# A change to a kernel

A Trainium2 kernel in Tile. Each change is traced through the code before it is run; then its result is given, and at the end why.

## The reference

~~~python
import math
import jax, jax.numpy as jnp
from jax import lax
import numpy as np
D_MODEL = 1024
BATCH = 1
SEQ = 2048
DEPTH = 1
GLA_HEADS = 4
GLA_DK = 64
GLA_DV = 128
GLA_QK_WIDTH = GLA_HEADS * GLA_DK
GLA_WIDTH = GLA_HEADS * GLA_DV
GATE_RANK = 16
GATE_NORMALIZER = 16.0
CHUNK = 64
CONV_WIDTH = D_MODEL // 2
CONV_GROUPS = 8
CONV_K = 3
MIX_WIDTH = GLA_WIDTH + CONV_WIDTH
D_FF = int(math.ceil(8 * D_MODEL / 3 / 256) * 256)
NORM_EPS = 1e-6
COL_Q = GLA_QK_WIDTH
COL_K = GLA_QK_WIDTH
COL_V = GLA_WIDTH
COL_G = GLA_WIDTH
COL_A = GATE_RANK
COL_CB = CONV_WIDTH
COL_CC = CONV_WIDTH
COL_CH = CONV_WIDTH
IN_COLS = COL_Q + COL_K + COL_V + COL_G + COL_A + COL_CB + COL_CC + COL_CH
kernel_name = "hymba_gla_shortconv_block"
def rmsnorm(x, g):
    xf = x.astype(jnp.float32)
    y = xf * lax.rsqrt(jnp.mean(xf * xf, axis=-1, keepdims=True) + NORM_EPS)
    return (y * g.astype(jnp.float32)).astype(x.dtype)
def gla_chunked(q, k, v, log_a):
    bsz, seq, heads, dk = q.shape
    dv = v.shape[-1]
    n_chunks = seq // CHUNK
    def to_chunks(t):
        return t.astype(jnp.float32).reshape(bsz, n_chunks, CHUNK, heads, t.shape[-1]).transpose(1, 0, 3, 2, 4)
    q, k, v, log_a = to_chunks(q), to_chunks(k), to_chunks(v), to_chunks(log_a)
    b = jnp.cumsum(log_a, axis=-2)
    b_last = b[..., -1:, :]
    q_i = q * jnp.exp(b)
    k_i = k * jnp.exp(-b)
    k_s = k * jnp.exp(b_last - b)
    causal = jnp.tril(jnp.ones((CHUNK, CHUNK), dtype=bool))
    scores = jnp.einsum('nbhck,nbhsk->nbhcs', q_i, k_i)
    scores = jnp.where(causal, scores, 0.0)
    o_intra = jnp.einsum('nbhcs,nbhsv->nbhcv', scores, v)
    chunk_kv = jnp.einsum('nbhsk,nbhsv->nbhkv', k_s, v)
    chunk_decay = jnp.exp(b_last[..., 0, :])
    def step(state, inp):
        dec, kv_c = inp
        return dec[..., None] * state + kv_c, state
    state0 = jnp.zeros((bsz, heads, dk, dv), jnp.float32)
    _, state_prev = lax.scan(step, state0, (chunk_decay, chunk_kv))
    o_inter = jnp.einsum('nbhck,nbhkv->nbhcv', q_i, state_prev)
    o = o_intra + o_inter
    return o.transpose(1, 0, 3, 2, 4).reshape(bsz, seq, heads, dv)
def causal_depthwise_conv(u, w):
    seq = u.shape[1]
    u_pad = jnp.pad(u, ((0, 0), (CONV_K - 1, 0), (0, 0)))
    y = w[0] * u_pad[:, 0:seq]
    for j in range(1, CONV_K):
        y = y + w[j] * u_pad[:, j:j + seq]
    return y
def setup_inputs(seed: int = 0) -> dict:
    key = jax.random.key(seed)
    ks = jax.random.split(key, 16)
    f32 = jnp.float32
    n = lambda k, shape, scale: (jax.random.normal(k, shape, f32) * scale)
    return {
        "x": n(ks[0], (BATCH, SEQ, D_MODEL), 1.0),
        "norm1_g": 1.0 + n(ks[1], (DEPTH, D_MODEL), 0.02),
        "w_in": n(ks[2], (DEPTH, D_MODEL, IN_COLS), D_MODEL ** -0.5),
        "w_gate_up": n(ks[3], (DEPTH, GATE_RANK, GLA_QK_WIDTH), GATE_RANK ** -0.5),
        "b_gate": n(ks[4], (DEPTH, GLA_QK_WIDTH), 0.01),
        "gla_norm_g": 1.0 + n(ks[5], (DEPTH, GLA_DV), 0.02),
        "conv_w": n(ks[6], (DEPTH, CONV_K, CONV_WIDTH), CONV_K ** -0.5),
        "w_out": n(ks[7], (DEPTH, MIX_WIDTH, D_MODEL), MIX_WIDTH ** -0.5),
        "norm2_g": 1.0 + n(ks[8], (DEPTH, D_MODEL), 0.02),
        "w_ffn_gate": n(ks[9], (DEPTH, D_MODEL, D_FF), D_MODEL ** -0.5),
        "w_ffn_up": n(ks[10], (DEPTH, D_MODEL, D_FF), D_MODEL ** -0.5),
        "w_ffn_down": n(ks[11], (DEPTH, D_FF, D_MODEL), D_FF ** -0.5),
        "norm_f_g": 1.0 + n(ks[12], (D_MODEL,), 0.02),
    }
def reference(x, norm1_g, w_in, w_gate_up, b_gate, gla_norm_g, conv_w, w_out,
              norm2_g, w_ffn_gate, w_ffn_up, w_ffn_down, norm_f_g):
    bsz, seq, _ = x.shape
    splits = np.cumsum([COL_Q, COL_K, COL_V, COL_G, COL_A, COL_CB, COL_CC])
    for l in range(DEPTH):
        h = rmsnorm(x, norm1_g[l])
        proj = h @ w_in[l]
        p_q, p_k, p_v, p_g, p_a, c_b, c_c, c_h = jnp.split(proj, splits, axis=-1)
        q = p_q.reshape(bsz, seq, GLA_HEADS, GLA_DK) * (GLA_DK ** -0.5)
        k = p_k.reshape(bsz, seq, GLA_HEADS, GLA_DK)
        v = p_v.reshape(bsz, seq, GLA_HEADS, GLA_DV)
        gate_logits = (p_a @ w_gate_up[l] + b_gate[l]).astype(jnp.float32)
        log_a = (jax.nn.log_sigmoid(gate_logits) / GATE_NORMALIZER).reshape(bsz, seq, GLA_HEADS, GLA_DK)
        o = gla_chunked(q, k, v, log_a)
        o = rmsnorm(o, gla_norm_g[l]).astype(x.dtype)
        o = o * jax.nn.silu(p_g.reshape(bsz, seq, GLA_HEADS, GLA_DV))
        o_gla = o.reshape(bsz, seq, GLA_WIDTH)
        u = c_c * c_h
        o_conv = c_b * causal_depthwise_conv(u, conv_w[l])
        mixed = jnp.concatenate([o_gla, o_conv], axis=-1) @ w_out[l]
        x = x + mixed
        h2 = rmsnorm(x, norm2_g[l])
        ffn = (jax.nn.silu(h2 @ w_ffn_gate[l]) * (h2 @ w_ffn_up[l])) @ w_ffn_down[l]
        x = x + ffn
    return rmsnorm(x, norm_f_g)
_drawn_inputs = setup_inputs
def setup_inputs(seed=0):
    import zlib
    import numpy as np
    out = dict(_drawn_inputs(seed))
    spreads = {}
    factors = {'b_gate': 8.0, 'gla_norm_g': 6.834, 'norm2_g': 4.98, 'norm_f_g': 2.887}
    for name, (base, spread) in spreads.items():
        noise = np.random.default_rng([zlib.crc32(name.encode()), seed]).standard_normal(out[name].shape)
        drawn = base * np.exp(spread * noise) if base else spread * noise
        out[name] = __import__('jax').numpy.asarray(drawn.astype(out[name].dtype))
    for name, factor in factors.items():
        out[name] = (out[name] * factor).astype(out[name].dtype)
    return out
~~~

## The kernel

This version passes the check below. Parts that the changes do not touch are left out, as marked.

~~~python
from contextlib import ExitStack, contextmanager
from collections import deque
from functools import partial
from itertools import chain
import concourse.bass as bass
import concourse.tile as tile
from concourse import mybir
from concourse._compat import with_exitstack
from concourse.masks import make_identity
F32 = mybir.dt.float32
F32R = mybir.dt.float32r
U32 = mybir.dt.uint32
I32 = mybir.dt.int32
AF = mybir.ActivationFunctionType
ALU = mybir.AluOpType
PSUM = bass.MemoryType.PSUM
DRAM = bass.MemoryType.DRAM
P = 128
D = 1024
SEQ = 2048
PB = 512
NB = SEQ // PB
KD = D // P
PT = PB // P
HEADS = 4
DFF = 2816
NF = DFF // P
# ... lines 28 to 33 stand in the diff
    ("S3", "T3"), ("S4", "B22"), ("A22", "T4"),
]
LATER = ("B21", "T3", "B22", "T4")
WHOLE = ("T3", "B22", "T4")
C_G1, C_G2, C_GF, C_BG, C_GN, C_CW = 0, 8, 16, 24, 26, 27
N_SMALL = 39
@with_exitstack
def tile_hymba_block(ctx, tc, x, xt, win, wa, wgu, wout, wffn, wdown, wdown_first, small, out):
    nc = tc.nc
    act, dve, pool, pe = nc.scalar, nc.vector, nc.gpsimd, nc.tensor
    def pool_of(name, bufs, **kw):
        return ctx.enter_context(tc.tile_pool(name=name, bufs=bufs, **kw))
    const = pool_of("const", 1)
    opp = pool_of("opp", 28)
    rawp = pool_of("rawp", 2)
    wqp = pool_of("wqp", 4)
    tp = pool_of("tp", 9)
    tiny = pool_of("tiny", 2)
    ps = pool_of("ps", 8, space=PSUM)
    dram = pool_of("dram", 1, space=DRAM)
    mixing = ExitStack()
    mixer = mixing.enter_context(tc.tile_pool(name="mixer", bufs=1))
    mtiny = mixing.enter_context(tc.tile_pool(name="mtiny", bufs=2))
    bx = [mixing.enter_context(tc.tile_pool(name="bx", bufs=11)), None]
    ident = const.tile([P, P], F32, name="ident")
    make_identity(nc, ident)
    ones = const.tile([P, P], F32, name="ones")
    dve.memset(ones[:], 1.0)
    mask = mixer.tile([P, 2, P], F32, name="mask")
    dve.memset(mask[:], 1.0)
    pool.affine_select(
        out=mask[:], in_=mask[:], compare_op=ALU.is_ge, fill=0.0, base=0,
        pattern=[[0, 2], [1, P]], channel_multiplier=-1,
    )
    one_t = ones[:, 0:1]
    eps = const.tile([P, 1], F32, name="eps")
    dve.memset(eps[:], EPS)
    sml = const.tile([P, N_SMALL], F32, name="sml")
    nc.sync.dma_start(sml[:], small)
    minus_bg = const.tile([P, 2], F32, name="minus_bg")
    dve.tensor_scalar(minus_bg[:], sml[:, C_BG : C_BG + 2], -1.0, None, ALU.mult)
    wgu_sb = mixer.tile([96, 256], F32R, name="wgu_sb")
    wa_sb = mixer.tile([P, 23 * 32], F32R, name="wa_sb")
    dve.memset(wa_sb[:].bitcast(F32), 0.0)
    scores = mixer.tile([P, HEADS, P], F32, name="scores")
    dve.memset(scores[:], 0.0)
    carry = mixer.tile([P, 2, P], F32, name="carry")
    state = [mixer.tile([P, P], F32, name=f"state{i}") for i in range(2)]
    halo = mixer.tile([P, 4, 2], F32, name="halo")
    dve.memset(halo[:], 0.0)
    def scratch(name, n):
        return [
            [dram.tile([P, PB], F32, name=f"{name}{b}_{i}") for i in range(n)] for b in range(NB)
        ]
    def made_ahead(name, n):
        return dram.tile([P, PB] if n in WHOLE else [P, 2, PB], F32, name=name)
    s_kq, s_d, s_v, s_g = scratch("sk", 4), scratch("sd", 2), scratch("sv", 4), scratch("sg", 4)
    s_x1 = scratch("sx", KD)
    s_mix = [
        [dram.tile([P, PB] if b < 2 else [P, 2, PB], F32, name=f"sm{b}_{k}") for k in range(4)]
        for b in range(NB)
    ]
    s_conv = {n: [made_ahead(f"sc{n}_{k}", n) for k in range(2)] for _, n in PRODUCTS}
    s_gla = [dram.tile([P, HEADS, 2, PB], F32, name=f"sgla{b}") for b in range(NB)]
    s_act = [
        [
            {
                n: made_ahead(f"sa{half}_{m}_{n}", n)
                for n in ("B11", "B12", "B21", "B22", "T1", "T2", "T3", "T4")
            }
            for m in range(NF // 2)
        ]
        for half in range(2)
    ]
    s_h2 = {n: [dram.tile([P, PB], F32, name=f"sf{n}_{k}") for k in range(4)] for n in LATER}
    s_h2p = {
        n: [made_ahead(f"sh{n}_{k}", n) for k in range(4)] for _, n in PRODUCTS
    }
    s_h1 = {
        n: [made_ahead(f"si{n}_{k}", n) for k in range(4)] for _, n in PRODUCTS
# ... lines 114 to 127 left out
    last_out = []
    unit_splits, unsplit, held, last_plus, with_marks = [], [], [], [], []
    all_plus = []
# ... lines 131 to 144 left out
    def split_in_order(src, hi, lo, gain=None):
# ... lines 146 to 149 left out
        if gain is None:
            late.append(lambda: dve.tensor_tensor(lo, src, top, ALU.subtract))
        else:
            late.append(
# ... lines 154 to 166 left out
    def newton(y, v, l, y0):
        dve.tensor_tensor(l, y0, y0, ALU.mult)
        dve.scalar_tensor_tensor(l, l, -0.5, v, ALU.mult, ALU.mult)
        dve.scalar_tensor_tensor(y, l, 1.5, y0, ALU.add, ALU.mult)
# ... lines 171 to 176 left out
    def position_rstd(n, rbs, *sums):
        s, rb = bank("rs"), bank("rb_ps")
        tot, v, l = [s[:, i * PT : (i + 1) * PT] for i in range(3)]
        y = tiny.tile([P, PT], F32, name="py", tag="py")[:]
        for t in range(PT):
            for i, ssq in enumerate(sums):
# ... lines 183 to 186 left out
        dve.tensor_scalar(v, tot, 1.0 / n, EPS, ALU.mult, ALU.add)
# ... lines 188 to 195 left out
        rbs.append(rb)
    def rsqrt_by_exponent(v, l, y):
        li = l.bitcast(I32)
        dve.tensor_scalar(li, v.bitcast(I32), 1, None, ALU.arith_shift_right)
        dve.tensor_scalar(y.bitcast(I32), li, -1, 0x5F3759DF, ALU.mult, ALU.add)
        for _ in range(3):
            dve.tensor_tensor(l, v, y, ALU.mult)
            dve.scalar_tensor_tensor(l, l, -0.5, y, ALU.mult, ALU.mult)
            dve.scalar_tensor_tensor(y, l, 1.5, y, ALU.add, ALU.mult)
    last_rep = []
    def finish_rstd(v, tot, n, rb=None):
# ... lines 207 to 209 left out
        dve.tensor_scalar(v[:], tot[:], 1.0 / n, EPS, ALU.mult, ALU.add)
        newton((v if rb is None else rb)[:], v[:], l[:], y0[:])
    background = []
    pace, ahead, hurry, steady, hasty = [0], [], [], [], []
    def step():
        while background:
            try:
                next(background[0])
                return
            except StopIteration:
                background.pop(0)
# ... lines 221 to 239 left out
    def unhurried():
        hurry.clear()
        steady.append(True)
# ... lines 243 to 246 left out
    def hastened(steps, n):
        hasty.append(True)
        for i, _ in enumerate(steps):
            if i == n:
                hasty.clear()
            yield
    def h1_paced():
        with_marks.append(True)
# ... lines 255 to 257 left out
    def drain_background(until=lambda: False):
        while background and not until():
# ... lines 260 to 266 left out
    def combine(src, g, rb, put):
        order = [kj for k in range(4) for kj in ((k, 0), (k, 1), (k + 4, 1), (k + 4, 0))]
        ahead, made = deque(), deque()
        def fetch():
            if order:
# ... lines 272 to 274 left out
                ahead.append((k, j, h))
        def quad():
            k, j, h = ahead.popleft()
            fetch()
            with behind(last_plus if with_marks else []):
                return scaled(col(g + k), rb[j], h)
        def keep(*args):
            made.append(args)
            if not with_marks:
                put(*made.popleft())
        def kept():
            while made:
                with behind(last_out + last_plus):
                    put(*made.popleft())
        def subtract(y, a, b):
            with behind(last_plus if with_marks else []):
# ... lines 291 to 325 left out
    def weight_quarter(src):
# ... lines 327 to 330 left out
        else:
            h = wqp.tile([P, 2, PB], F32R, name="wq", tag="wq")
            if n == PB // 2:
                halves.append(h[:, :, n:])
# ... lines 335 to 341 left out
    def raw_weights(src):
# ... lines 343 to 345 left out
        raw_loads.append(load(raw, src))
        return raw
    def unit_weights(src, raw=None, between=()):
# ... lines 349 to 366 left out
        mix(s1, a21, a22, ALU.add)
# ... lines 368 to 383 left out
    def weights_in_step(src, w, after):
# ... lines 385 to 388 left out
        with behind([all_plus[-after]]):
            dve.tensor_tensor(s1, a21, a22, ALU.add)
# ... lines 391 to 395 left out
        with behind(last_out + last_plus):
# ... lines 397 to 399 left out
        with behind(last_out + last_plus):
            w["S4"] = weight_quarter(a12)
        yield
        with behind(last_out + last_plus):
            w["A22"] = weight_quarter(a22)
        yield
    def product_step(o, w, op, k, first):
        n = len(op)
        c = slice(k * P, (k + 1) * P)
        wh, wl = w[:, 0, c], w[:, 1, c]
        xh, xl = op[k][:, 0, :], op[k][:, 1, :]
        pe.matmul(o[:], wh, xh, start=first and k == 0, stop=False, skip_group_check=True)
        pe.matmul(o[:], wh, xl, start=False, stop=False, skip_group_check=True)
        return pe.matmul(o[:], wl, xh, start=False, stop=k == n - 1, skip_group_check=True)
    def unit(src, ops, into=None, onto=None, raw=None, between=(), rest=None, after=None):
# ... lines 415 to 433 left out
        def plus(t, o):
            if ordered:
                queued(dve, lambda: dve.tensor_tensor(t[:], o[:], t[:], ALU.add))
            else:
                with behind(held if rest is not None else []):
                    last_plus[:] = [dve.tensor_tensor(t[:], o[:], t[:], ALU.add)]
                    all_plus.extend(last_plus)
# ... lines 441 to 444 left out
        def copied(name, o, at):
            if onto is not None:
                return plus(onto[at], o)
            t = tt(name) if into is None else into[at]
            last_out[:] = [act.activation(t[:], o[:], AF.Copy)]
# ... lines 450 to 482 left out
    def due(n):
        for o in undivided.pop(n, ()):
            with behind(last_out):
# ... lines 486 to 497 left out
    def row_stats(b):
        ssq = mtiny.tile([P, PT, 2], F32, name="ssq", tag="ssq")
        def fetch(t):
            xs = [bt("xn") for _ in range(2)]
            for e, xn in enumerate(xs):
# ... lines 503 to 507 left out
        for t in range(PT):
# ... lines 509 to 511 left out
            with behind(last_out + held):
                for e, xn in enumerate(xs):
                    act.activation(xn[:], xn[:], AF.Square, accum_out=ssq[:, t, e : e + 1])
            yield
        dve.tensor_tensor(ssq[:, :, 0], ssq[:, :, 0], ssq[:, :, 1], ALU.add)
        squares[b] = ssq
    def rows_rstd(ssq, rb):
        v, l, y = [mtiny.tile([P, PT], F32, name=n, tag=n) for n in ("msq", "rl", "ry")]
        dve.tensor_scalar(v[:], ssq, 1.0 / D, EPS, ALU.mult, ALU.add)
# ... lines 521 to 525 left out
        rb.append(bank("rb_ps"))
# ... lines 527 to 530 left out
    def opening():
# ... lines 532 to 547 left out
        for k in range(KD):
# ... lines 549 to 569 left out
        for k in range(KD):
# ... lines 571 to 579 left out
        ordered.append(True)
# ... lines 581 to 606 left out
        def estimate(b):
            v, l, y = [mtiny.tile([P, PT], F32, name=n, tag=n) for n in ("msq", "rl", "ry")]
            s = squares[b]
            if b == 0:
                queued(
                    dve, lambda: dve.tensor_tensor(s[:, :, 0], s[:, :, 0], s[:, :, 1], ALU.add)
                )
            queued(
                dve,
                lambda: dve.tensor_scalar(v[:], s[:, :, 0], 1.0 / D, EPS, ALU.mult, ALU.add),
# ... lines 617 to 620 left out
        def spread(v, l, y):
            for f in (
                lambda: dve.tensor_tensor(l[:], y[:], y[:], ALU.mult),
                lambda: dve.scalar_tensor_tensor(l[:], l[:], -0.5, v[:], ALU.mult, ALU.mult),
                lambda: dve.scalar_tensor_tensor(v[:], l[:], 1.5, y[:], ALU.add, ALU.mult),
# ... lines 626 to 651 left out
        ops = no_operands()
        def final(n, k, y):
            p = opp.tile([P, 2, PB], F32R, name="op", tag="op")
            ops.setdefault(n, []).append(p)
# ... lines 656 to 671 left out
        def column(u, j, r, k):
# ... lines 673 to 676 left out
            return step3(o[u, j, r], w[u, n], k, p, k == 0, k == KD - 1)
# ... lines 678 to 684 left out
        in_psum = [(k, 0) for k in range(4, KD)]
# ... lines 686 to 722 left out
        with behind([done]):
            for k in range(6, KD):
# ... lines 725 to 730 left out
        for k in range(4, KD):
# ... lines 732 to 734 left out
        with behind([mark]):
            for k in range(KD):
# ... lines 737 to 751 left out
        with behind([done]):
            for k in range(2, KD):
# ... lines 754 to 757 left out
        for k in range(KD):
# ... lines 759 to 762 left out
        with behind([mark]):
            for k in range(KD):
# ... lines 765 to 774 left out
        with behind([mark]):
            for r in range(2):
                for k in range(KD):
# ... lines 778 to 801 left out
    def gate_weights():
        raw = bt("wa", (P, KD, 32))
# ... lines 804 to 812 left out
    def h1_ahead():
        def put(n, k, h):
# ... lines 815 to 819 left out
            for e, y in enumerate((hi, lo)):
# ... lines 821 to 827 left out
        ops = no_operands()
# ... lines 829 to 848 left out
        with tc.issue_after(last_hi[0].ins):
            act.activation(wgu_sb[:], factor[0:96, 0:256], AF.Copy)
        dve.tensor_tensor(
            wgu_sb[low, :], factor[low, 0:256], wgu_sb[low, :].bitcast(F32), ALU.subtract
        )
    def gate(half, ops, mark=None):
        a = bank("a_ps")
        names = "B11", "T1", "B21", "B22"
        with behind([mark] if mark else []):
            for n in names:
                for k in range(4):
                    q = {"B11": 3 * k + 1, "T1": 3 * k, "B21": 2 * k + 13, "B22": 2 * k + 12}[n]
                    w = wa_sb[:, 32 * q : 32 * q + P]
                    for e in range(2):
                        pe.matmul(
                            a[:], w, ops[n][k][:, e, :],
                            start=(n, k, e) == ("B11", 0, 0),
                            stop=n == "B22" and k == 3 and e == 1, skip_group_check=True,
                        )
        if mark:
            yield
        stacks = []
        if half == 0:
            second_factor()
        for j in range(2):
            stack = bx[0].tile([96, PB], F32R, name="a_sb", tag="b")
            r, low = [slice(32 * n, 32 * n + 32) for n in (j, 1 - j)]
            with behind(held):
                act.activation(stack[r, :], a[r, :], AF.Copy)
                act.activation(stack[64:96, :], a[r, :], AF.Copy)
                dve.tensor_tensor(stack[low, :], a[r, :], stack[r, :].bitcast(F32), ALU.subtract)
            stacks.append(stack)
        yield
        for j in range(2):
            small = decays[2 * half + j] = [
                mtiny.tile([P, 2, PT], F32, name=n, tag=n, bufs=4) for n in ("em", "dn", "el")
            ]
            for i in range(2):
                z = bank("z")
                pe.matmul(
                    z[:], wgu_sb[:, i * P : (i + 1) * P], stacks[j][:], start=True, stop=True
                )
                forget_gate(2 * half + j, i, z, *small)
                yield
    def forget_gate(b, i, z, em, dn, el):
        bg = col(C_BG + i)
        t1, t2 = bt("g1"), bt("g2")
        act.activation(t1[:], z[:], AF.Abs, bias=bg)
        act.activation(t2[:], z[:], AF.Relu, bias=minus_bg[:, i : i + 1], scale=-1.0)
        act.activation(t1[:], t1[:], AF.Exp, scale=-1.0)
        act.activation(t1[:], t1[:], AF.Ln, bias=one_t)
        dve.scalar_tensor_tensor(t2[:], t2[:], -1.0, t1[:], ALU.mult, ALU.subtract)
        for t in range(PT):
            s = slice(t * P, (t + 1) * P)
            dve.tensor_tensor_scan(t1[:, s], ones[:], t2[:, s], 0.0, ALU.mult, ALU.add)
        bs = t1.rearrange("p (a b) -> p a b", b=P)
        dd = t2.rearrange("p (a b) -> p a b", b=P)
        act.activation(em[:, i, :], bs[:, :, 63], AF.Exp, scale=1.0 / 16.0)
        dve.tensor_tensor(dd, bs, bs[:, :, 63:64].to_broadcast([P, PT, P]), ALU.subtract)
        act.activation(el[:, i, :], dd[:, :, P - 1], AF.Exp, scale=1.0 / 16.0)
        dve.tensor_tensor(dn[:, i, :], em[:, i, :], el[:, i, :], ALU.mult)
        store(s_d[b][i][:], t2[:])
    def pair_out(y, dst):
        hi = tp.tile([P, PB], F32R, name="hi", tag="t")
        split(y[:], hi[:], y[:].bitcast(F32R))
        store(dst[:, 0, :], hi[:].bitcast(F32))
        store(dst[:, 1, :], y[:])
    def in_proj(half, ops, raw=None, between=(), rest=None):
        def units():
            if half == 0:
                yield unit(win[2], ops, raw=raw, between=between, rest=rest)
            for u in range(0 if half else 3, 12):
                yield unit(win[u], ops, after=2 if half and u < 3 else None)
        units = units()
        for dst, i0 in ((s_kq, 0), (s_kq, 2), (s_v, 0), (s_v, 2)):
            if half == 0 and dst is s_kq:
                continue
            for r, j, c, p in next(units):
                store(dst[2 * half + j][i0 + r][:], settled(c, p)[:])
        for i0 in (0, 2):
# ... lines 929 to 935 stand in the diff
            for r in range(2):
                i = i0 + r
                left = halo[:, i, :]
                for j in range(2):
                    s = tp.tile([P, PB + 2], F32, name="u", tag="t")
                    dve.tensor_tensor(s[:, 2:], ch[r, j][:], cc[r, j][:], ALU.mult)
                    act.activation(s[:, 0:2], left, AF.Copy)
                    left = s[:, PB : PB + 2]
                    y = cc[r, j]
                    act.activation(y[:], s[:, 0:PB], AF.Copy, scale=col(C_CW + i))
                    for n in (1, 2):
                        dve.scalar_tensor_tensor(
                            y[:], s[:, n : n + PB], col(C_CW + 4 * n + i), y[:], ALU.mult, ALU.add
                        )
                if half == 0:
                    act.activation(halo[:, i, :], left, AF.Copy)
            for r, j, c, _ in next(units):
                y = cc[r, j]
                dve.tensor_tensor(y[:], c[:], y[:], ALU.mult)
                dst = s_mix[2 * half + j][i0 + r]
                if half:
                    pair_out(y, dst)
                else:
                    store(dst[:], y[:])
    def gla_half(half):
        chunks = [(b, t) for b in (2 * half, 2 * half + 1) for t in range(PT)]
        with tc.issue_after(last_silu[0].ins):
            tables = act.preload_act_table_set("natural_log_exp_and_others")
        fetched = gla_fetch(*chunks[0])
        yield
        with tc.issue_after(tables.ins):
            cur = gla_scaled(*fetched)
        yield
        o = None
        for n, (b, t) in enumerate(chunks):
            s = gla_scores(b, t, *cur)
            yield
            if n + 1 < len(chunks):
                fetched = gla_fetch(*chunks[n + 1])
            if o is not None:
                yield from gla_finish(*chunks[n - 1], *o)
            o = gla_outputs(b, t, *s)
            if n + 1 < len(chunks):
                cur = gla_scaled(*fetched)
            yield
        yield from gla_finish(b, t, *o)
        done.add((b, t))
        yield
    decays = {}
    done = set()
    def gla_fetch(b, t):
        s = slice(t * P, (t + 1) * P)
        kq, e, vt, g = [bt(n, (P, 4, P)) for n in ("kq", "ee", "vt", "gt")]
        for dst, src in ((kq, s_kq[b]), (e[:, 2:4, :], s_d[b]), (vt, s_v[b]), (g, s_g[b])):
            for i, r in enumerate(src):
                load(dst[:, i, :], r[:, s])
        return kq, e, vt, g
    def gla_scaled(kq, e, vt, g):
        act.activation(e[:, 0:2, :], e[:, 2:4, :], AF.Exp, scale=-1.0 / 16.0)
        act.activation(e[:, 2:4, :], e[:, 2:4, :], AF.Exp, scale=1.0 / 16.0)
        dve.tensor_tensor(kq[:, 0:2, :], kq[:, 0:2, :], e[:, 0:2, :], ALU.mult)
        dve.scalar_tensor_tensor(
            kq[:, 2:4, :], kq[:, 2:4, :], 0.125, e[:, 2:4, :], ALU.mult, ALU.mult
        )
        return kq, e, vt, g
    def gla_scores(b, t, kq, kt, v, g):
        sc = [ps.tile([P, 2, P], F32, name="sc", tag="mm") for _ in range(2)]
        for i in range(2):
            for e in range(2):
                r = slice(64 * e, 64 * e + 64)
                pe.matmul(sc[e][:, i, :], kq[r, i, :], kq[r, 2 + i, :], start=True, stop=True)
        smv = scores.rearrange("p (i e) c -> p e i c", e=2)
        for e in range(2):
            dve.copy_predicated(smv[:, e], mask[:].bitcast(U32), sc[e][:])
        kt_ps = ps.tile([P, 2, P], F32, name="kt_ps", tag="mm")
        for i in range(2):
            pe.transpose(kt_ps[:, i, :], kq[:, i, :], ident[:])
        v_ps = ps.tile([P, HEADS, P], F32, name="v_ps", tag="mm")
        for h in range(HEADS):
            pe.transpose(v_ps[:, h, :], v[:, h, :], ident[:])
        act.activation(kt[:, 0:2, :], kt_ps[:], AF.Copy)
        act.activation(v[:], v_ps[:], AF.Copy)
        if b or t:
            em = decays[b][0]
            for i in range(2):
                act.activation(carry[:, i, :], state[i][:], AF.Copy, scale=em[:, i, t : t + 1])
        return kq, kt, v, g
    def gla_outputs(b, t, kq, kt, v, g):
        first = b == 0 and t == 0
        _, dn, el = decays[b]
        o = [ps.tile([P, 2, P], F32, name="o_ps", tag="mm") for _ in range(2)]
        for i in range(2):
            for e in range(2):
                h = 2 * i + e
                pe.matmul(
                    o[e][:, i, :], scores[:, h, :], v[:, h, :], start=i == 0, stop=first,
                    skip_group_check=True,
                )
        for i in range(0 if first else 2):
            for e in range(2):
                r = slice(64 * e, 64 * e + 64)
                pe.matmul(
                    o[e][:, i, :], kq[r, 2 + i, :], carry[r, i, :], start=False, stop=True,
                    skip_group_check=True,
                )
        if b < NB - 1 or t < PT - 1:
            kv = ps.tile([P, 2, P], F32, name="kv", tag="mm")
            for i in range(2):
                for e in range(2):
                    pe.matmul(
                        kv[64 * e : 64 * e + 64, i, :], kt[:, i, 64 * e : 64 * e + 64],
                        v[:, 2 * i + e, :], start=True, stop=True,
                    )
            for i in range(2):
                last = el[:, i, t : t + 1]
                if first:
                    dve.tensor_scalar(state[i][:], kv[:, i, :], last, None, ALU.mult)
                else:
                    kvs = mtiny.tile([P, P], F32, name="kvs", tag="kvs", bufs=1)
                    dve.tensor_scalar(kvs[:], kv[:, i, :], last, None, ALU.mult)
                    dve.scalar_tensor_tensor(
                        state[i][:], state[i][:], dn[:, i, t : t + 1], kvs[:], ALU.mult, ALU.add
                    )
        ssq, l, y0 = [mtiny.tile([P, HEADS], F32, name=n, tag=n) for n in ("hsq", "hl", "hy")]
        sq = mtiny.tile([P, P], F32, name="sq", tag="rep")
        for h in range(HEADS):
            act.activation(
                sq[:], o[h % 2][:, h // 2, :], AF.Square, accum_out=ssq[:, h : h + 1]
            )
        dve.tensor_scalar(ssq[:], ssq[:], 1.0 / P, EPS, ALU.mult, ALU.add)
        rsqrt(ssq[:], ssq[:], l[:], y0[:])
        osb = bt("osb", (P, HEADS, P))
        parts = osb.rearrange("p (i e) c -> p e i c", e=2)
        factors = ssq.rearrange("p (i e c) -> p e i c", e=2, c=1)
        for e in range(2):
            dve.tensor_tensor(
                parts[:, e], o[e][:], factors[:, e].to_broadcast([P, 2, P]), ALU.mult
            )
        return osb, g
    def gla_finish(b, t, osb, g):
        ot = ps.tile([P, HEADS, P], F32, name="ot", tag="mm")
        for h in range(HEADS):
            pe.transpose(ot[:, h, :], osb[:, h, :], ident[:])
        dve.scalar_tensor_tensor(osb[:], ot[:], col(C_GN), g[:], ALU.mult, ALU.mult)
        yield
        with behind(last_out + last_plus):
            split(osb[:], g[:].bitcast(F32R), osb[:].bitcast(F32R))
        for e, y in enumerate((g, osb)):
            store(s_gla[b][:, :, e, t * P : (t + 1) * P], y[:])
    def plain_weights(src, n):
        raw = rawp.tile([P, 4, PB], F32, name="raw", tag="raw")
        load(raw[:, 0:n, :], src)
        for i in range(n):
            h = weight_quarter(raw[:, i, :])
            for k in range(4):
                yield h[:, 0, k * P : (k + 1) * P], h[:, 1, k * P : (k + 1) * P]
    def sum_squares(ssq, y, first):
        if first:
            act.activation(ssq[:], y, AF.Square)
        else:
            q = tt("q")
            act.activation(q[:], y, AF.Square)
            dve.tensor_tensor(ssq[:], ssq[:], q[:], ALU.add)
    def conv_operands():
        def subtract(y, a, b):
            with behind(last_plus):
                dve.tensor_tensor(y[:], a[:], b[:], ALU.subtract)
        yield from pause(4)
        def divided(y, n, k):
            with behind(last_out + last_plus):
                pair_out(y, s_conv[n][k])
        for k in range(2):
            b11, b12, b22, b21 = [
                tiny.tile([P, PB], F32, name="mx", tag=tag, bufs=bufs)
                for tag, bufs in (("ssx0", 1), ("ssx1", 1), ("rb", 2), ("rb", 2))
            ]
            for y, src in (
                (b11, s_mix[0][k]), (b12, s_mix[1][k]), (b22, s_mix[1][k + 2]), (b21, s_mix[0][k + 2]),
            ):
                load(y[:], src[:])
            yield
            t3 = tt("t3")
            subtract(t3, b22, b12)
            store(s_conv["T3"][k][:], t3[:])
            subtract(b12, b12, b11)
            divided(b11, "B11", k)
            yield
            subtract(b22, b22, b12)
            divided(b12, "T1", k)
            yield
            t4 = tt("t4")
            subtract(t4, b21, b22)
            store(s_conv["T4"][k][:], t4[:])
            divided(b21, "B21", k)
            yield
            divided(b22, "T2", k)
            yield
    def mix_operands():
        for _ in ahead.pop():
            pass
        s_conv["B22"] = s_mix[1][2:4]
        ops = no_operands()
        for _, n in PRODUCTS:
            ops[n] = [(load_undivided if n in WHOLE else load_pair)(p) for p in s_conv[n]]
            if n in WHOLE:
                undivided[n] = ops[n]
        return ops, [[load_pair(s_gla[j][:, k]) for j in range(2)] for k in range(HEADS)]
    def residual(d0):
        y = {}
        for i, (r, j) in enumerate(((0, 0), (1, 1), (0, 1), (1, 0))):
            if d0 or i > 1:
                y[r, j] = tt("y")
            else:
                y[r, j] = tiny.tile([P, PB], F32, name="y", tag="rb")
            load(y[r, j][:], xt[j, :, d0 + r, :])
        return y
    def first_out_proj(y, conv, heads):
        ssq = [
            tiny.tile([P, PB], F32, name=f"ssx{j}", tag=f"ssx{j}", bufs=1) for j in range(2)
        ]
        for d0 in range(0, KD, 2):
            raw = raw_weights(wout[d0 // 2]).rearrange("p a (b e c) -> p (a b) e c", e=2, c=P)
            quads = [raw[:, k : k + 2, e, :] for e, k in ((0, 4), (0, 6), (1, 6), (1, 4))]
            w = unit_weights(None, quads)
            wh = [weight_quarter(raw[:, 0:HEADS, e, :]) for e in range(2)]
            def mul(i, o=None):
                first = o is None
                o = bank() if first else o
                n, m = PRODUCTS[i]
                for k in range(2):
# ... lines 1166 to 1174 stand in the diff
            plus((1, 1), ob)
            due("T3")
            tick()
            mul(2, oa)
            plus((0, 1), oa)
            due("B22")
            o = mul(3)
            tick()
            mul(4, oa)
            plus((1, 1), oa)
            due("T4")
            mul(5, ob)
            plus((0, 1), ob)
            tick()
            mul(6, oa)
            plus((1, 0), oa)
            tick()
            following = residual(d0 + 2) if d0 + 2 < KD else None
            for e in range(2):
                po = [bank() if e or j else o for j in range(2)]
                for k in range(HEADS):
                    c = slice(k * P, (k + 1) * P)
                    for j in range(2):
                        for part in range(2):
                            pe.matmul(
                                po[j][:], wh[e][:, 0, c], heads[k][j][:, part, :],
                                start=k + part == 0 and e + j > 0, stop=False,
                                skip_group_check=True,
                            )
                    for j in range(2):
                        pe.matmul(
                            po[j][:], wh[e][:, 1, c], heads[k][j][:, 0, :], start=False,
                            stop=k == HEADS - 1, skip_group_check=True,
                        )
                    if k % 2:
                        tick()
                for j in range(2):
                    plus((e, j), po[j])
                    store(s_x1[j][d0 + e][:], y[e, j][:])
                    sum_squares(ssq[j], y[e, j][:], d0 + e == 0)
            y = following
        return ssq
# ... lines 1217 to 1240 stand in the diff
                            ys[e, j] = tt("y")
                            load(ys[e, j][:], xt[2 * half + j, :, d0 + e, :])
                for _ in range(1 if d0 == KD - 2 else 2):
                    next(rest if d0 == KD - 2 else ahead, None)
                tick()
            if d0 == 0:
                ssq += [
                    tiny.tile([P, PB], F32, name=f"ssx{j}", tag=f"ssx{j}", bufs=1)
                    for j in range(2)
                ]
            for e in range(2):
                for j in range(2):
                    b, dt = 2 * half + j, d0 + e
                    y = ys[e, j]
                    dve.tensor_tensor(y[:], y[:], o[e, j][:], ALU.add)
                    store(s_x1[b][dt][:], y[:])
                    sum_squares(ssq[j], y[:], dt == 0)
        return ssq
    def h2_first(ssq, ops):
        for _ in range(6):
            yield
        rb = []
        for j in range(2):
            rb.append(tiny.tile([P, PB], F32, name="rb2", tag="rb"))
            column_rstd(ssq[j], D, rb[j])
            yield
        with tc.issue_after(last_exp[0].ins):
            act.preload_act_table_set("silu_and_others")
        def put(n, k, h):
            if n in LATER:
                store(s_h2[n][k][:], h[:])
            else:
                ops[n].append(split_op(h[:]))
        yield from combine(lambda k, j: s_x1[j][k][:], C_G2, rb, put)
    def h2_rest(ops):
        hs = deque()
        order = [(n, k) for n in LATER[:-1] for k in range(4)]
        def fetch():
            if order:
                n, k = order.pop(0)
                h = bt("h")
                load(h[:], s_h2[n][k][:])
                hs.append((n, h))
        for _ in range(4):
            fetch()
        while hs:
            for _ in range(2):
                n, h = hs.popleft()
                ops[n].append(split_op(h[:]))
                fetch()
            yield
        for k in range(4):
            o = opp.tile([P, 2, PB], F32R, name="op", tag="op")
            whole = o[:, 1, :].bitcast(F32)
            load(whole, s_h2[LATER[-1]][k][:])
            ops[LATER[-1]].append(o)
            unsplit.append((whole, o))
    def h2_ahead(ssq):
        rb = []
        for j in range(2):
            yield
            yield from position_rstd(D, rb, ssq[j])
            yield
        def put(n, k, h):
            if n in WHOLE:
                store(s_h2p[n][k][:], h[:])
            else:
                store_split(s_h2p[n][k], h)
        yield from combine(lambda k, j: s_x1[2 + j][k][:], C_G2, rb, put)
    def load_h2():
        ops, loads = no_operands(), raw_loads[-2]
        for _, n in PRODUCTS:
            for k in range(4):
                with tc.issue_after(loads.ins):
                    o = (load_whole if n in WHOLE else load_pair)(s_h2p[n][k])
                ops[n].append(o)
        return ops
    def ffn_up(half, ops):
        for m in range(NF // 2):
            first = half == 1 and m == 0
# ... lines 1321 to 1330 left out
            if half == 1 and m >= LAST_GROUP:
                values.append(("B12", b12))
            values += [("T1", t1), ("T2", t2), ("T3", t3), ("T4", t4)]
            background.insert(0, split_later(s_act[half][m], values))
# ... lines 1335 to 1348 left out
    def ffn_down(half):
# ... lines 1350 to 1352 left out
        for u, m0 in enumerate(GROUPS):
# ... lines 1354 to 1369 left out
            for d0 in range(0, KD, 2):
                src = wdown[4 * u - 4 + d0 // 2] if u else wdown_first[d0 // 2]
                if u == 0 and d0 == 2:
# ... lines 1373 to 1375 left out
                if u == 0:
                    for d in (d0, d0 + 1):
                        if d < KD - 1:
                            pair = opp.tile([P, 2, PB], F32, name="y", tag="op")
                        for j in range(2):
                            y[d, j] = pair[:, j, :] if d < KD - 1 else bt("y")[:]
                    unit(src, ops, {(r, j): y[d0 + r, j] for r in range(2) for j in range(2)})
                    continue
                xs = []
                if u < 3:
                    for d in (d0, d0 + 1):
                        xs.append((y[d, u - 1], bt("x1")))
                        load(xs[-1][1][:], s_x1[2 * half + u - 1][d][:])
                if last and half and d0 == KD - 2:
                    last_unit(src, ops, [act_op(half, m, "B12") for m in ms], y, ssq)
                    break
                onto = {(r, j): y[d0 + r, j] for r in range(2) for j in range(2)}
                unit(src, ops, onto=onto, raw=None if d0 else raw)
                for r, j in ((0, 0), (1, 1), (0, 1), (1, 0)):
                    yy = onto[r, j]
                    if last and half:
                        sum_squares(ssq[j], yy, j not in begun)
                        begun.add(j)
                    elif last:
                        store(s_x1[2 * half + j][d0 + r][:], yy)
                for yy, x1 in xs:
                    dve.tensor_tensor(yy, x1[:], yy, ALU.add)
        if half == 0:
            ahead[:] = [finish_later(half)]
    def finish_later(half):
        for j in range(2):
            ssq = tiny.tile([P, PB], F32, name="ssx0", tag="ssx0", bufs=1)
            for d in range(KD):
# ... lines 1409 to 1415 left out
            for d in range(KD):
# ... lines 1417 to 1421 left out
    def last_unit(src, ops, b12, y, ssq):
# ... lines 1423 to 1450 left out
        def factors(part, *between):
            n = parts[part][2] // P
            tot = totals[part]
            v, y0 = [tiny.tile([P, PT], F32, name="py", tag="py")[:, 0:n] for _ in range(2)]
            l = tot[:, PT : PT + n]
            between = iter(between)
            then(dve, lambda: dve.tensor_scalar(v, tot[:, 0:n], 1.0 / D, EPS, ALU.mult, ALU.add))
# ... lines 1458 to 1463 left out
            then(dve, lambda: dve.scalar_tensor_tensor(v, l, 1.5, y0, ALU.add, ALU.mult))
# ... lines 1465 to 1510 left out
        def taken(part, r, o):
            j, _, n = parts[part]
            s = sl(part)
            d = KD - 2 + r
            yy = y[d, j][:, s]
            then(dve, lambda: dve.tensor_tensor(yy, o[:, 0:n], yy, ALU.add))
            then(act, lambda: act.activation(q[j, r][:, s], yy, AF.Square))
        def gained_in(part, r):
            then(act, lambda: gain(KD - 2 + r, parts[part][0], sl(part)))
        def summed(part, r, eng):
            j, _, n = parts[part]
            s = sl(part)
            then(
                eng,
                lambda: eng.tensor_tensor(ssq[j][:, s], ssq[j][:, s], q[j, r][:, s], ALU.add),
            )
        for d in range(KD - 2):
# ... lines 1528 to 1534 left out
        summed("j0", 0, dve)
        gained_in("j0", 0)
        taken("j0", 1, columns_of("j0", 1))
        summed("j0", 1, dve)
        gained_in("j0", 1)
        taken("p0", 0, columns_of("p0", 0))
        summed("p0", 0, dve)
# ... lines 1542 to 1545 left out
        summed("p0", 1, dve)
# ... lines 1547 to 1576 left out
    ops, raw, between, steps, rest = opening()
    hurry.append(True)
    background.extend(
# ... lines 1580 to 1585 left out
    ops = load_pairs(s_h1)
    ahead.append(conv_operands())
    background.extend([pause(3), hastened(gla_half(0), 14), gate(1, ops)])
# ... lines 1589 to 1594 left out
    ahead.append(h2_ahead(ssq))
# ... lines 1596 to 1600 left out
    for half in range(2):
# ... lines 1602 to 1607 left out
_OUTS = [((NB, P, KD, PB), "float32")]
def _layout(i):
# ... lines 1610 to 1624 left out
    wa = np.zeros((P, KD, 32), w.dtype)
    wa[:, :, :16] = w[:, a : a + 16].reshape(KD, P, 16).transpose(1, 0, 2)
# ... lines 1627 to 1632 left out
    def stream(m, n, group):
        t = np.stack([tiles(m, d * P) for d in range(KD)])
        t = t.reshape(KD // group, group, -1, P, P).transpose(0, 2, 1, 3, 4).reshape(n, 16, P, P)
        return t.transpose(0, 2, 1, 3).reshape(n, P, 4, PB)
    wd = np.asarray(i["w_ffn_down"])[0]
    def down(m0, n):
        us = []
        for d0 in range(0, KD, 2):
            t0, t1 = [tiles(wd, (d0 + e) * P)[2 * m0 : 2 * (m0 + n)] for e in range(2)]
            us.append(np.stack([t0[0::2], t0[1::2], t1[1::2], t1[0::2]]))
# ... lines 1643 to 1653 left out
    return {
        "x": c(x),
        "xt": c(x.reshape(NB, PB, KD, P).transpose(0, 3, 2, 1)),
# ... lines 1657 to 1665 left out
def kernel(**inputs):
# ... lines 1667 to 1674 left out
    for name in _INS:
        a = given[name]
        arrays[f"in_{name}_dram"] = a
        args.append(
            nc.dram_tensor(
# ... lines 1680 to 1682 left out
    for i, (shape, dtype) in enumerate(_OUTS):
        dt = _mybir.dt.from_np(_np.dtype(dtype))
        args.append(nc.dram_tensor(f"out_{i}_dram", shape, dt, kind="ExternalOutput").ap())
# ... lines 1686 to 1690 left out
~~~

## The check

Each version is built for the chip and then run in the instruction-level simulator with its race detector on. The run must end, and the outputs must be finite and agree with the reference within bounds. A version can fail by a data race, a semaphore race, a deadlock, NaN or inf, wrong values, a read of memory that it has not written, or a refusal by the build. The simulator fills memory that was never written with NaN and refuses most reads of bytes that still belong to an earlier tile. Tile gives a tile its slot at its first write; tiles of one tag take their slots in the order in which the code first writes them, while other ready work may be reordered; a deadlock over slots is found when the kernel is built.

## Change 1, to the kernel above

~~~diff
--- before.py
+++ after.py
@@ -28,6 +28,7 @@
 GROUPS = (0, 2, 5, 8)
 LAST_GROUP = GROUPS[-1]
 EARLY = 7
+LATE_HEADS = 4, 5, 6, 7, 0, 1, 2, 3
 EPS = 1e-6
 PRODUCTS = [
     ("A11", "B11"), ("S1", "T1"), ("S2", "T2"), ("A12", "B21"),
@@ -929,7 +930,7 @@
             for r, j, c, p in next(units):
                 store(s_g[2 * half + j][i0 + r][:], silu(c, p)[:])
         if half:
-            background.append(gla_half(half))
+            background.append(hastened(gla_half(half), 9))
         for i0 in (0, 2):
             cc = {(r, j): settled(c, p) for r, j, c, p in next(units)}
             ch = {(r, j): c for r, j, c, _ in next(units)}
@@ -1166,9 +1167,10 @@
                     product_step(o, w[n], conv[m], k, first)
                 return o
             def plus(at, o):
-                last_plus[:] = [dve.tensor_tensor(y[at][:], o[:], y[at][:], ALU.add)]
-                last_out[:] = last_plus
-                all_plus.extend(last_plus)
+                summed = dve.tensor_tensor(y[at][:], o[:], y[at][:], ALU.add)
+                all_plus.append(summed)
+                if d0 == 0:
+                    last_plus[:] = last_out[:] = [summed]
             oa = mul(0)
             plus((0, 0), oa)
             ob = mul(1)
@@ -1217,24 +1219,24 @@
     def build_mix():
         def pair(b, k):
             return load_pair(s_gla[b][:, k] if k < HEADS else s_mix[b][k - HEADS])
-        return [[pair(2 + j, k) for j in range(2)] for k in range(KD)]
+        return {k: [pair(2 + j, k) for j in range(2)] for k in LATE_HEADS}
     def out_proj(ops, ahead, rest):
         ssq, half = [], 1
         ws = chain.from_iterable(plain_weights(wout[u], 4) for u in range(4))
         for d0 in range(0, KD, 2):
             o = {(e, j): bank() for e in range(2) for j in range(2)}
-            for k in range(KD):
+            for n, k in enumerate(LATE_HEADS):
                 for e in range(2):
                     wh, wl = next(ws)
                     for j in range(2):
                         m = ops[k][j]
-                        pe.matmul(o[e, j][:], wh, m[:, 0, :], start=k == 0, stop=False)
+                        pe.matmul(o[e, j][:], wh, m[:, 0, :], start=n == 0, stop=False)
                         pe.matmul(o[e, j][:], wh, m[:, 1, :], start=False, stop=False)
                     for j in range(2):
                         pe.matmul(
-                            o[e, j][:], wl, ops[k][j][:, 0, :], start=False, stop=k == KD - 1
+                            o[e, j][:], wl, ops[k][j][:, 0, :], start=False, stop=n == KD - 1
                         )
-                if k == 3:
+                if n == 3:
                     ys = {}
                     for e in range(2):
                         for j in range(2):
~~~

### Trace

1. The hunks, in order.
- Hunk 1 adds `LATE_HEADS = 4, 5, 6, 7, 0, 1, 2, 3`, a module tuple.
- Hunk 2 wraps `gla_half(1)` as `hastened(gla_half(half), 9)`. It touches the list `hasty` and the pacing of the background.
- Hunk 3 changes `plus` in `first_out_proj`. `all_plus` grows as before, but `last_plus` and `last_out` are set only when `d0 == 0`.
- Hunk 4 makes `build_mix` return a dict and load the pairs in order 4..7, 0..3. It touches pair tiles, `s_gla` and `s_mix`.
- Hunk 5 makes the `out_proj` loop run `for n, k in enumerate(LATE_HEADS)`, with `start`, `stop` and the residual load keyed on `n`. It touches four PSUM banks per `d0`, the weight iterator `ws` and the dict `ops`.

2. Hunk 1. Is the name bound where it is used? It stands at module level beside `EARLY`, before `build_mix` and `out_proj` run. It has eight entries, each of 0..7 once, and `KD = 1024 // 128 = 8`. The name resolves and the permutation is complete.

3. Hunk 2. `hastened` does `hasty.append(True)`, then `for i, _ in enumerate(steps): if i == n: hasty.clear(); yield`. With n = 9 the clear happens on the tenth item. Does `gla_half(1)` yield ten times? There are 2 half-blocks of 4 chunks, so 8 chunks. There are two yields before the loop, then two or more per trip, plus one inside `gla_finish`. Trip n = 0 gives yields 3 and 4; trip 1 gives three (scores, finish, end), 5 to 7; trip 2 gives 8 to 10. The tenth item exists, so the flag does not stay set for ever. The wrapped generator delivers every step of the inner one, so no `s_gla` store is dropped. How `hasty` changes the pace lies in lines left out; no printed line makes it alter an operand.

4. Hunk 3. The statement `last_plus[:] = last_out[:] = [summed]` fills both lists with the same instruction. For `d0 = 0` each `plus` sets them, as before. For `d0 = 2, 4, 6` they keep the last sum of `d0 = 0`, unless another printed writer such as `copied` replaces them. Who reads them? The readers are `with behind(last_out + last_plus)` in `weights_in_step`, `gla_finish`, `divided` and the like. If `behind` places ordering edges, an older instruction in the list gives a weaker order and cannot point forward to a later instruction. Data order for `y[at]` and `o` is derived from the tile accesses, since the add reads `o[:]` and writes `y[at][:]`. `all_plus` gains one entry per call, so `all_plus[-after]` still names a recent sum. The helper `behind` itself is left out, but nothing printed shows a value depending on these lists. The add takes one PSUM input `o` and one SBUF input `y`, which is what the Trainium skill's PSUM page allows for a VectorE instruction (at most one tensor input from PSUM).

5. Hunk 4. `pair(2 + j, k)` reads `s_gla[b][:, k]` for k < 4 and `s_mix[b][k - 4]` otherwise. First trip: k = 4, j = 0 reads `s_mix[2][0]`; j = 1 reads `s_mix[3][0]`. Middle trip: k = 0 reads `s_gla[2][:, 0]` and `s_gla[3][:, 0]`. Last: k = 3 reads `s_gla[2][:, 3]` and `s_gla[3][:, 3]`. The dict key is k, so `ops[k][j]` still names the operand of mixing row block k. Blocks 2 and 3 of `s_mix` are written by `pair_out(y, dst)` under `if half:`, in both planes, and `s_gla[b]` by `gla_finish`. That makes 16 pairs, as many as before, only in another order. First use in `out_proj` follows the same order 4..7, 0..3, so the load order and the consumption order agree. The caller that drains the background is left out.

6. Hunk 5, accumulation flags. For `d0 = 0`, bank `o[0, 0]`: n = 0 (k = 4) has `start=n == 0` on its first matmul, the following ones have `start=False`, and n = 7 (k = 3) closes with `stop=n == KD - 1`. Each of the four banks gets exactly one `start` matmul. By the Trainium skill's PSUM page that first matmul clears the `has_written` bits of its zone and overwrites, and later ones add. The group is sound. `ys` is filled at n = 3, before the sums after the loop.

7. Hunk 5, the weights. Which weight tile meets `ops[4]` at n = 0? The line is `wh, wl = next(ws)`, and `ws = chain.from_iterable(plain_weights(wout[u], 4) for u in range(4))` has no `-` or `+`. `plain_weights` goes `for i in range(n)` over `raw[:, i, :]` and `for k in range(4)` over 128-column pieces. The stream of one `wout[u]` is therefore its 16 tiles in stored order.

8. What is the stored order? `first_out_proj` views the same `wout[d0 // 2]` as `"p a (b e c) -> p (a b) e c", e=2, c=P`. Stored tile number t is thus row block t // 2 and column e = t % 2. There `raw[:, 0:HEADS, e, :]` multiplies `heads[k]`, loaded from `s_gla[j][:, k]`, and row blocks 4 to 7 feed the conv product. So tiles 0 to 7 hold row blocks 0..3 (heads), and tiles 8 to 15 row blocks 4..7 (conv). The removed loop `for k in range(KD)` agrees: k = 0 took tiles 0 and 1 with `ops[0]`.

9. Now the new trips for `d0 = 0`.
- n = 0: k = 4, tiles 0 and 1, which are `w_out` row block 0, against `ops[4]`, the conv rows `s_mix[2][0]` and `s_mix[3][0]`.
- n = 3: k = 7, tiles 6 and 7, row block 3, against conv block 7.
- n = 4: k = 0, tiles 8 and 9, row block 4, against head 0.
- n = 7: k = 3, tiles 14 and 15, row block 7, against head 3.

Every pairing is off by four blocks. Could a host change restore it? No hunk touches `_layout`, `stream` or `plain_weights`, and a permuted `wout` would upset `first_out_proj`, which reads the same tensor with fixed positions.

10. Is the error visible? The sum becomes conv rows times head weights plus head rows times conv weights, for positions 1024 to 2047. `w_out` is random with scale `MIX_WIDTH ** -0.5`, and the heads carry `gla_norm_g` enlarged 6.834 times, so `mixed` is not small beside x. It goes into `s_x1`, through the norm and feed-forward, to the output. The values stay finite, since each operand is finite and the next norm bounds the scale.

11. Weighing. Steps 2 to 6 show no fault in printed lines; the pacing of the background cannot be fully followed, so a build deadlock stays a small possibility. Step 9 holds on every schedule: half the sequence gets an output projection with swapped row blocks. The forecast is a run that ends with finite but wrong values.

Verdict before the run: it gives wrong values (chance of passing: 3 in 100).

### Result

The version gave wrong values.

~~~text
output 0 (1, 2048, 1024): relative error 9.808e-01 (under 2e-2 is asked for); farthest at (0, 1364, 627): 12.348628044128418 for -8.863494873046875
~~~

## Trying a fix

Step 9 found this fault: output 0's relative error 9.808e-01 is its swapped row blocks, and the farthest position, 1364, lies in the late half. `plain_weights` must start at its third quarter, for `out_proj` only; no second printed place has the slip.

~~~diff
--- before.py
+++ after.py
@@ -1084,9 +1084,9 @@
         for e, y in enumerate((g, osb)):
             store(s_gla[b][:, :, e, t * P : (t + 1) * P], y[:])
-    def plain_weights(src, n):
+    def plain_weights(src, n, i0=0):
         raw = rawp.tile([P, 4, PB], F32, name="raw", tag="raw")
         load(raw[:, 0:n, :], src)
         for i in range(n):
-            h = weight_quarter(raw[:, i, :])
+            h = weight_quarter(raw[:, (i0 + i) % n, :])
             for k in range(4):
                 yield h[:, 0, k * P : (k + 1) * P], h[:, 1, k * P : (k + 1) * P]
@@ -1223,5 +1223,7 @@
     def out_proj(ops, ahead, rest):
         ssq, half = [], 1
-        ws = chain.from_iterable(plain_weights(wout[u], 4) for u in range(4))
+        ws = chain.from_iterable(
+            plain_weights(wout[u], 4, LATE_HEADS[0] // 2) for u in range(4)
+        )
         for d0 in range(0, KD, 2):
             o = {(e, j): bank() for e in range(2) for j in range(2)}
~~~

With `i0 = 2` the quarters come as 2, 3, 0, 1, two row blocks each, so the weights arrive as blocks 4 to 7 and then 0 to 3, which is `LATE_HEADS`. Tile counts, loads and the order of tile writes stay the same, and any other caller keeps `i0 = 0`. The failing version was built and ran to the end, so a new deadlock is unlikely. A second value fault behind the large error remains a small risk. Chance of passing: 94 in 100.

The patched version passed the check.

The run confirms that starting at quarter `i0 = 2` for `out_proj` pairs each weight tile with the operand of its own row block; the patched version was not run on a chip. The patch cures the fault, adds no ordering and keeps every hunk of the change. The pass is of all hunks together, so the pacing by `hastened` and the narrower `last_plus` and `last_out` are not proven alone. That tile counts and the order of tile writes stay the same rests in part on `weight_quarter`, whose body is partly left out; the pass agrees with it.

## Why change 1 failed

The rule comes from the code: `next(ws)` delivers weights by position and `ops[k][j]` delivers operands by index, so the two agree only while both follow one order. Before the change, `for k in range(KD)` kept both in stored order. A chip would compute the same wrong products, since the pairing is fixed in the program; the failing version was not run on one.

The trace in hindsight. The forecast was right. Steps 7 to 9 decided it, and they hold.

Step 4 rested on the left-out body of `behind`, and step 3 on left-out pacing. The doubt about a build deadlock in step 11 is settled: the failing version built and ran to its outputs, and the patched version passed. Step 10 judged the size of the error without computing it; the run bears it out.

To carry over. When a change permutes the order of a contraction loop, check each stream that the loop consumes by position, such as a generator of weights, for the same permutation as the operands it takes by index.
